# A change to a kernel

A Trainium2 kernel in raw Bass. Each change is traced through the code before it is run; then its result is given, and at the end why.

## The inputs

From the reference program:

~~~python
D_MODEL = 1024
BATCH = 1
SEQ = 256
DEPTH = 1
NSA_HEADS = 8
NSA_KV_GROUPS = 2
NSA_HPG = NSA_HEADS // NSA_KV_GROUPS
NSA_HEAD_DIM = 64
CMP_BLOCK = 32
CMP_STRIDE = 16
CMP_HIDDEN = 256
SLC_BLOCK = 64
SLC_COUNT = 16
WINDOW = 512
Q_BLOCK = 128
ROPE_THETA = 500000.0
ROPE_DIM = NSA_HEAD_DIM // 4
RET_HEADS = 4
RET_HEAD_DIM = 128
RET_CHUNK = 128
RET_ROT_BASE = 10000.0
MLP_HIDDEN = 4 * D_MODEL
NORM_EPS = 1e-6
NEG = -1e30
BIG = 1e30
NSA_Q_W = NSA_HEADS * NSA_HEAD_DIM
NSA_KV_W = NSA_KV_GROUPS * NSA_HEAD_DIM
RET_W = RET_HEADS * RET_HEAD_DIM
IN_SIZES = (NSA_Q_W, NSA_KV_W, NSA_KV_W, NSA_KV_W, NSA_KV_W, NSA_KV_W, NSA_KV_W, 3 * NSA_HEADS,
            RET_W, RET_W, RET_W, RET_W, D_MODEL, D_MODEL)
IN_WIDTH = sum(IN_SIZES)
MEM_LEN = 256
EPS = 1e-6
CHUNK = 64
SSD_D_INNER = D_MODEL
SSD_HEAD_DIM = 64
SSD_HEADS = SSD_D_INNER // SSD_HEAD_DIM
SSD_GROUPS = 2
SSD_STATE = 128
SSD_CONV = 4
SSD_CONV_CH = SSD_D_INNER + 2 * SSD_GROUPS * SSD_STATE
DT_MIN = 1e-3
def setup_inputs(seed=0):
    out = dict(first_inputs(seed))
    for name, value in second_inputs(seed + 1).items():
        if name != "x":
            out[name + "_2"] = value
    return out
def setup_inputs(seed=0):
    import zlib
    import numpy as np
    out = dict(_drawn_inputs(seed))
    spreads = {}
    factors = {'norm_mix': 2.808,
     'cmp_pos_k': 8.0,
     'cmp_pos_v': 2.811,
     'norm_mix_2': 2.838,
     'ssd_conv_b_2': 4.543,
     'ssd_norm_2': 5.445,
     'gla_b_a_2': 8.0,
     'gla_norm_2': 8.0,
     'norm_xattn_2': 8.0,
     'norm_mem_2': 8.0,
     'norm_ffn_2': 12.1,
     'norm_final_2': 8.011,
     'ssd_D_2': 8.0}
    for name, (base, spread) in spreads.items():
        noise = np.random.default_rng([zlib.crc32(name.encode()), seed]).standard_normal(out[name].shape)
        drawn = base * np.exp(spread * noise) if base else spread * noise
        out[name] = __import__('jax').numpy.asarray(drawn.astype(out[name].dtype))
    for name, factor in factors.items():
        out[name] = (out[name] * factor).astype(out[name].dtype)
    return out
~~~

## The kernel

This version passes the check below. Parts that the changes do not touch are left out, as marked.

~~~python
import math
from collections import deque, namedtuple
from contextlib import ExitStack
import numpy as np
import concourse.bass as bass
import concourse.mybir as mybir
F32 = mybir.dt.float32
F32R = mybir.dt.float32r
I32 = mybir.dt.int32
ALU = mybir.AluOpType
ACT = mybir.ActivationFunctionType
AX = mybir.AxisListType
P = 128
D = 1024
EPS = 1e-6
NEG = -1e30
RAW = 4
PARTS = 5
TILE = 1024
ROOM = 28100
NEVER = 1 << 30
CONSTS = dict(upper=128, after=128, causal=128, cmask=30, crow=2, inv=72, keep=256, strips=32, own=8, decay=1024)
COLS = dict(norm_mix=8, norm_mlp=8, norm_mix_2=8, ssd_norm_2=8, gla_norm_2=2, norm_xattn_2=8, norm_mem_2=8,
            norm_ffn_2=8, conv_w=48, conv_b=12, gla_b=4, pe_k=16, pe_v=16)
# ... lines 25 to 34 stand in the diff
    "y_sq", "y_sum", "y_rstd", "y_out", "yT_gain", "yT_hi", "yT", "la", "la_min", "la_ln", "bcum", "bexp", "qt", "kt",
    "klast", "khexp", "kh", "dec", "e2", "r", "o_sum", "o_rstd", "o_out", "oT2_hi", "oT2",
    "px_max", "px", "mk_hi", "mk_lo", "mv_hi", "qx_hi", "pxT_hi", "ox_hi", "last_row", "last_sum", "out_act", "out_rows",
)
Group = namedtuple("Group", "bank at use")
class Tile:
    def __init__(self, i, srcs, k, n, raw, h, l, load):
        self.i, self.srcs, self.k, self.n = i, srcs, k, n
        self.raw, self.h, self.l = raw, h, l
        self.slot, self.load = i % RAW, load
        self.release = None
def offsets(sizes):
    at, out = 0, {}
# ... lines 48 to 59 left out
        self.tensor, self.at = tensor, at
# ... lines 61 to 64 left out
def build(nc, a, out):
    with ExitStack() as ctx:
        def sbuf(name, shape, dt=F32):
            return ctx.enter_context(nc.sbuf_tensor(name, shape, dt))
        raws, parts = sbuf("raws", [P, RAW, TILE]), sbuf("parts", [P, PARTS, 2, TILE], F32R)
        consts, cols = sbuf("consts", [P, offsets(CONSTS)[1]]), sbuf("cols", [P, offsets(COLS)[1]])
        rows, posi = sbuf("rows", [P, offsets(ROWS)[1]]), sbuf("posi", [P, 2], I32)
        x, big = sbuf("x", [P, 2, D]), sbuf("big", [P, 2, D])
        w2k, w2v, wa2 = sbuf("w2k", [P, 2, 2, 64]), sbuf("w2v", [P, 2, 64]), sbuf("wa2", [80, 512])
        ident_, junk, half, ssq = sbuf("ident", [P, P]), sbuf("junk", [P, D]), sbuf("half", [P, 16]), sbuf("ssq", [P, 256])
        rows_rstd = sbuf("rows_rstd", [P, 256])
        final_col = sbuf("final_col", [P, 16])
        ident = ident_[:, :]
# ... lines 78 to 80 left out
        psum = ctx.enter_context(nc.psum_tensor("ps", [P, 8, 512], F32))
        s = {n: ctx.enter_context(nc.semaphore("s_" + n)) for n in SEMS}
        landed = [ctx.enter_context(nc.semaphore(f"s_landed{i}")) for i in range(RAW)]
        taken = [ctx.enter_context(nc.semaphore(f"s_taken{b}")) for b in range(8)]
# ... lines 85 to 88 left out
        const, col, row = table(consts, CONSTS), table(cols, COLS), table(rows, ROWS)
        early = offsets(CONSTS)[0]["decay"][0]
        upper, after = const("upper"), const("after")
# ... lines 92 to 102 left out
        xT = pair(0, 8)
# ... lines 104 to 108 left out
        rstd = [[v[:, t:t + 1] for t in range(2)] for v in rstd2]
        zsums = [[stat(1) for _ in range(2)] for _ in range(2)]
        zsq, zboth, zrstd = ([stat(1) for _ in range(2)] for _ in range(3))
        mlp_rstd, x_scale, x_minus = stat(2), stat(2), stat(2)
        gain2 = final_col[:, 8:16]
# ... lines 114 to 120 left out
        qkv = r1.take(2 * 1560).rearrange("p (t n) -> p t n", t=2)
# ... lines 122 to 130 left out
        sig1, w1k = chunks(sig1_all, 16), sig1_all.rearrange("p (j n) -> p j n", j=16)
# ... lines 132 to 152 left out
        w1v = f32(4096, 4096).rearrange("p (j n) -> p j n", j=16)
        rqT, rkT = (chunks(r1.take(1024), 4) for _ in range(2))
        RS = chunks(rqk_all[:, 0:1536], 4)
        decay = chunks(const("decay"), 4)
# ... lines 157 to 185 left out
        X = r2.take(2048).rearrange("p (t n) -> p t n", t=2)
# ... lines 187 to 206 left out
        mem = zs_all.rearrange("p (t n) -> p t n", t=2)
# ... lines 208 to 219 left out
        dst_of = {MIX: xT, MLP: xT, MIX2: xT, MEM: memT, XATTN: xT, FFN: xT}
        BLOCKS = [(t, q) for q in range(2) for t in range(2)]
        where = {}
# ... lines 223 to 225 left out
        def tensor(e):
            count, uses, fifo, seen = 0, [0] * 8, deque(range(8)), {}
            def need(sem, n):
                if seen.get(id(sem), 0) < n:
                    seen[id(sem)] = n
                    e.wait_ge(sem, n)
            def out_of(*names):
                for name in names:
                    need(taken[where[name].bank], where[name].use)
# ... lines 235 to 256 left out
            def weight(src, k, n, paired=False):
# ... lines 258 to 265 left out
                load = 16 * len(srcs) + (tiles[i - RAW].load if i >= RAW else 0)
# ... lines 267 to 273 left out
            def fm(name, w, c0, cn, hT, ready, first=0, paired=False):
                K = w.shape[0] // P
                for q0 in range(256 * first, cn, 256):
                    nb = min(256, cn - q0)
                    own = [weight(w[k0 * P:(k0 + 4) * P, c0 + q0:c0 + q0 + nb], 4, nb, paired) for k0 in range(0, K, 4)]
                    b = bank()
                    for c in range(0, nb, P):
                        ps = psum[:, b, 2 * c:2 * c + 256]
                        for k in range(K):
                            t = own[k // 4]
                            need(s["lo"], t.i + 1)
                            ready(k)
                            wh, wl = (v[:, k % 4, c:c + P] for v in (t.h, t.l))
                            e.matmul(ps, wh, hT[0][:, k, :], start=k == 0, stop=False)
                            e.matmul(ps, wh, hT[1][:, k, :], start=False, stop=False)
                            last = e.matmul(ps, wl, hT[0][:, k, :], start=False, stop=k == K - 1)
                            if c + P >= nb and k % 4 == 3 and k < K - 1:
                                t.release = done(last)
                        if c + P < nb:
                            yield
                    ends(last, (name, q0 // 256), b)
                    own[-1].release = count
                    yield
            def tm(name, w, c0, cn, hT, ready, ahead=False, first=0, depths=None):
                K = w.shape[0] // P
                depths = depths or [2] * (K // 2)
                for b0 in range(512 * first, cn, 512):
                    nb = min(512, cn - b0)
                    own = [bank(), bank()]
                    tile_at = lambda k0, deep: weight(w[k0 * P:(k0 + deep) * P, c0 + b0:c0 + b0 + nb], deep, nb)
                    asked = None
                    k0 = 0
                    for deep, next_deep in zip(depths, depths[1:] + [0]):
                        w_ = asked or tile_at(k0, deep)
                        asked = None
                        need(s["lo"], w_.i + 1)
                        for t in range(2):
                            ps, tok = psum[:, own[t], 0:nb], slice(t * P, t * P + P)
                            for k in range(k0, k0 + deep):
                                ready(k, t)
                                wh, wl = w_.h[:, k - k0, :], w_.l[:, k - k0, :]
                                e.matmul(ps, hT[0][:, k, tok], wh, start=k == 0, stop=False)
                                e.matmul(ps, hT[0][:, k, tok], wl, start=False, stop=False)
                                last = e.matmul(ps, hT[1][:, k, tok], wh, start=False, stop=k == K - 1)
                            if not next_deep:
                                ends(last, (name, b0 // 512, t), own[t])
                        w_.release = done(last) if next_deep else count
                        k0 += deep
                        if ahead and next_deep:
                            asked = tile_at(k0, next_deep)
                        yield
            fill = iter(())
# ... lines 326 to 348 left out
            def chain(*gens):
                for g in gens:
                    yield from g
            def run(*gens):
                for _ in chain(fill, *gens):
                    pass
            def turn(name, ins):
                b = bank()
                need(s["ident"], 16)
                for i, v in enumerate(ins):
                    last = e.transpose(psum[0:v.shape[1], b, i * P:(i + 1) * P], v, ident)
                ends(last, name, b)
            def turn_x(u, t, q):
                turn(("turn", u, t, q), [x[:, t, 512 * q + P * j:512 * q + P * j + P] for j in range(4)])
            def turn_mem(t, q):
                need(s["mem"], 16)
                turn(("turn", MEM, t, q), [mem[:, t, 512 * q + P * j:512 * q + P * j + P] for j in range(4)])
            def spread_rstd(n, u):
                b = bank()
                need(s["spread"], n)
                for t in range(2):
                    last = e.transpose(psum[:, b, t * P:t * P + P], rows_rstd[:, t * P:t * P + P], ident)
                ends(last, ("spread", u), b)
            def lead(first, hT, ready):
                own = [bank() for _ in first]
                for k0 in (0, 4):
                    for (name, q, w, c0), b in zip(first, own):
                        w_ = weight(w[k0 * P:(k0 + 4) * P, c0 + 256 * q:c0 + 256 * q + 256], 4, 256)
# ... lines 377 to 391 left out
            def after_residual(u, name, first):
                units = lead(first, xT, x_ready(u))
                for t in range(2):
                    out_of((name, 1, t))
                    turn_x(u, t, 1)
                    next(units)
                for _ in units:
                    pass
            def residual(u, name, gen):
                for n, _ in enumerate(gen):
                    if n == 5:
                        where["tail", u] = Group(None, count, None)
                    if n == 4:
                        for t in range(2):
# ... lines 406 to 412 stand in the diff
                zeros = junk[:, 0:P]
# ... lines 414 to 437 stand in the diff
            for t in range(2):
                turn(("qT", t), [two_heads(t, 2 * c) for c in range(4)])
            def hidden(i, w1, name):
                b = bank()
                need(s["win_end"], 2)
                need(s["windows"], i + 1)
                need(s[name], 64)
# ... lines 445 to 449 left out
            def hidden_T(i):
                b = bank()
                out_of(("hid", i))
                need(s["consts"], 16)
# ... lines 454 to 457 left out
            turn("kT", [two_heads(t, at) for at in (KS, KW) for t in range(2)])
            need(s["again"], 1)
            turn(("win", 0), [two_heads(t, KC + i) for i in range(2) for t in range(2)])
            step()
            turn(("win", 1), [two_heads(t, VC + i) for i in range(2) for t in range(2)])
            step()
            hidden(0, w1k, "w1k")
            step()
            hidden(1, w1v, "w1v")
# ... lines 467 to 472 left out
            need(s["w2k"], 32)
            ends(group(psum[:, b, 0:30], [(w2k[:, c, :, :].rearrange("p r d -> p (r d)"), hid[0][:, c, :])
# ... lines 475 to 478 left out
            need(s["w2v"], 16)
            ends(group(psum[0:120, b, 0:64], [(hid[1][:, c, :], w2v[:, c, :]) for c in range(2)]), "vc", b)
# ... lines 481 to 649 left out
            fill = chain(tm("z", w2, 0, 1024, xT, x_ready(MIX2)), fm("gq", w2, 2576, 512, xT, x_ready(MIX2)),
# ... lines 651 to 750 left out
            for t in range(2):
                b = bank()
                c0, c1 = 2 * t * 64, 2 * t * 64 + 64
# ... lines 754 to 793 left out
            fill = chain(fm("mk", wkv, 0, D, memT, x_ready(MEM)), tm("mv", wkv, D, D, memT, x_ready(MEM)))
# ... lines 795 to 846 left out
        def scalar(e):
# ... lines 848 to 854 left out
            def round_tile():
                nonlocal hi
                t = tiles[hi]
                e.wait_ge(landed[t.slot], t.load)
                if gives_back(hi):
                    e.wait_ge(s["pe"], gives_back(hi))
                e.activation(t.h, t.raw, ACT.Copy).then_inc(s["hi"], 1)
                hi += 1
# ... lines 863 to 880 left out
            def emptied(inst, name):
                inst.then_inc(taken[where[name].bank], 1)
            def out_of(name):
                e.wait_ge(taken[where[name].bank], where[name].use)
            def copy_out(dst, src, name, f=ACT.Copy, scale=None):
                full(name)
                emptied(e.activation(dst, src, f, scale=scaled(*scale) if scale else 1.0), name)
            nsum = 0
            def sum_of(v, t, q, u):
                nonlocal nsum
                if nsum >= 2:
                    e.wait_ge(s["sumsq"], nsum - 1)
                h = 512 * (nsum % 2)
                nsum += 1
                e.activation(junk[:, h:h + 512], v[:, t, 512 * q:512 * q + 512], ACT.Square, accum_out=sums[sq_of[u]][t][q],
                             scale=1 / 32).then_inc(s["sumsq"], 1)
            def rounds(u, q, eager=False, ts=(0, 1)):
                for t in ts:
                    name = ("turn", u, t, q)
                    if not eager or (t and u == XATTN):
                        full(name)
                    out_of(name)
                    e.activation(dst_of[u][0][:, 4 * q:4 * q + 4, t * P:t * P + P],
                                 chunks(big[:, t, 512 * q:512 * q + 512], 4), ACT.Copy).then_inc(s["xT_hi"], 1)
            def mixed(u, sig):
                for q in range(4):
                    full((("second", u), q))
                    e.wait_ge(s["mix"], 4 * u + q + 1)
                    e.activation(mixT[u][0][:, 2 * q:2 * q + 2, :], sig[:, 8 + 2 * q:10 + 2 * q, :], ACT.Copy).then_inc(s["mix_hi"], 1)
            def residual(name, u):
                for q in range(2):
# ... lines 912 to 916 left out
                    if u != "final":
                        rounds(u, q, q == 1)
                        if q:
                            until(where["turn", u, 1, 1].at + 1)
                        for t in range(2):
                            sum_of(x, t, q, u)
            def gates(sig, name):
                for q in range(8):
                    yield where[name, q].at + 2
# ... lines 926 to 957 stand in the diff
                    v = psum[:, where["qkv", blk, t].bank, :]
                    if blk == 0:
                        o = heads[:, t, 0:8, :].rearrange("p (h g) d -> p g h d", g=2)
                        v = v.rearrange("p (g h d) -> p g h d", g=2, d=64)
                    elif blk == 1:
                        o = qkv[:, t, 64 * KC:64 * KW].rearrange("p (n c) -> p n c", c=192)[:, :, 0:P]
                        v = v.rearrange("p (n c) -> p n c", c=P)
                    else:
                        o, v = qkv[:, t, 64 * KW:64 * NG + 24], v[:, 0:280]
                    copy_out(o, v, ("qkv", blk, t), scale=(MIX, t))
# ... lines 968 to 973 left out
            def tm_out(dst, name, blocks, u, f=ACT.Copy):
                for blk in range(blocks):
                    for t in range(2):
# ... lines 977 to 979 left out
                        e.activation(dst[:, t, 512 * blk:512 * blk + 512], psum[:, g.bank, :], f,
                                     scale=scaled(u, t)).then_inc(taken[g.bank], 1)
            def projections():
                yield from tm_out(rq, "rq", 1, MIX)
                yield from tm_out(rk, "rk", 1, MIX)
                yield from tm_out(rg, "rg", 1, MIX, ACT.Silu)
                yield from tm_out(rv, "rv", 1, MIX)
            put_behind(projections())
            for i in range(2):
                full(("win", i))
                A, T = (halves(v) for v in (win_a[i], psum[:, where["win", i].bank, :]))
                step(e.activation(A[0:64, :, :], T[0:64, :, 0::2], ACT.Copy))
                step(e.activation(A[64:P, 0, :], T[64:P, 1, 1::2], ACT.Copy))
                emptied(e.activation(A[64:P, 1, :], T[64:P, 0, 1::2], ACT.Copy), ("win", i))
# ... lines 994 to 997 left out
            e.dma_start(consts[:, early:], a["consts"][:, early:]).then_inc(s["decay"], 16)
            for t in range(2):
                out_of(("qkv", 2, t))
# ... lines 1001 to 1026 left out
            def scores(p):
# ... lines 1028 to 1034 left out
                for g in range(2):
                    S = halves(psum[:, where["S", p, g].bank, 0:2 * nk])
                    for br in range(2):
                        n = 2 * g + br
                        inst = e.activation(probs_of(p)[:, g, br, :], S[:, br, :], ACT.Exp, bias=nmax[:, p, n:n + 1],
                                            scale=0.125, accum_out=psums[:, p, n:n + 1])
# ... lines 1041 to 1056 left out
            for p in range(8):
# ... lines 1058 to 1068 left out
                if p in (5, 7):
                    t = (p - 5) // 2
                    full(("retT", t))
                    e.activation(retT[0][:, :, t * P:t * P + P], chunks(psum[:, where["retT", t].bank, :], 4),
                                 ACT.Copy).then_inc(s["retT_hi"], 1)
                if p % 4 == 3:
                    t = p // 4
                    full(("O", t))
                    e.activation(nsaT[0][:, :, t * P:t * P + P], chunks(psum[:, where["O", t].bank, :], 4),
                                 ACT.Copy).then_inc(s["oT_hi"], 1)
# ... lines 1079 to 1084 left out
            def up(q):
# ... lines 1086 to 1092 left out
                e.activation(ups[q % 4][0], r, ACT.Copy).then_inc(s["up_hi"], 1)
# ... lines 1094 to 1096 left out
            for q in range(2):
                for t in range(2):
                    e.wait_ge(s["z"], 2 * q + t + 1)
                    c = slice(512 * q, 512 * q + 512)
                    e.activation(z_squares[:, t, c], z[:, t, c], ACT.Square, accum_out=zsums[t][q], scale=1 / 32).then_inc(s["zsq"], 1)
# ... lines 1102 to 1105 left out
            def conv_in(q):
                full(("cv", q))
                out_of(("cv", q))
                for i in (2 * q, 2 * q + 1):
                    e.activation(cv[:, i, :], craw[:, i, 0:256], ACT.Identity, scale=cw[:, i, 0:1],
                                 bias=col("conv_b")[:, i:i + 1]).then_inc(s["conv_in"], 1)
# ... lines 1112 to 1121 left out
            for t in range(2):
                e.wait_ge(s["zrstd"], t + 1)
                e.activation(x[:, t, :], z[:, t, :], ACT.Copy, scale=rstd[sq_of[MIX2]][t]).then_inc(s["y"], 1)
            conv_in(2)
            e.wait_ge(s["rows"], 80)
# ... lines 1127 to 1148 left out
            e.activation(cs, psum[:, where["cs"].bank, 0:256], ACT.Copy).then_inc(s["cs_hi"], 1)
# ... lines 1150 to 1152 left out
            def seg(q):
# ... lines 1154 to 1169 left out
                for t in range(2):
                    out_of(("seg", q, 1))
                    e.activation(E(t, q), E(t, q), ACT.Exp, scale=-1.0).then_inc(s["decays"], 1)
# ... lines 1173 to 1180 left out
            def y_out(t, g):
                full(("yT", t, g))
                e.wait_ge(s["yT_gain"], 2 * g + t + 1)
                e.activation(yT[0][:, 4 * g:4 * g + 4, t * P:t * P + P], chunks(xs[:, t, 512 * g:512 * g + 512], 4),
                             ACT.Copy).then_inc(s["yT_hi"], 1)
# ... lines 1186 to 1203 left out
            e.activation(tmpg, bcum, ACT.Exp, scale=1 / 16).then_inc(s["bexp"], 1)
            e.activation(kt_, bcum, ACT.Exp, scale=-1 / 16).then_inc(s["bexp"], 1)
            until(where["la", 1].at + 5)
            e.wait_ge(s["klast"], 1)
            e.activation(kh, kh, ACT.Exp, scale=1 / 16).then_inc(s["khexp"], 1)
            e.activation(dec.unsqueeze(2), bcum.rearrange("p h (c n) -> p (h c) n", c=4)[:, :, 63:64], ACT.Exp,
                         scale=1 / 16).then_inc(s["dec"], 1)
# ... lines 1211 to 1216 left out
            e.dma_start(mem, a["mem_2"].rearrange("b (t p) d -> p (b t) d", p=P)).then_inc(s["mem"], 16)
            def o_T(j):
                full(("oT", j))
                e.wait_ge(taken[where["oT", j].bank], where["oT", j].use)
                t, c0 = j // 2, 4 * (j % 2)
                e.activation(oT[0][:, c0:c0 + 4, t * P:t * P + P], chunks(gr[:, t, 512 * (j % 2):512 * (j % 2) + 512], 4),
                             ACT.Copy).then_inc(s["oT2_hi"], 1)
# ... lines 1224 to 1239 left out
            def projections3():
                for q in range(4):
                    g = where["mk", q]
                    yield g.at + 1
                    e.wait_ge(taken[g.bank], g.use)
                    e.activation(mkT[0][:, 2 * q:2 * q + 2, :], mk[:, 2 * q:2 * q + 2, :], ACT.Copy).then_inc(s["mk_hi"], 1)
                for blk in range(2):
                    for t in range(2):
# ... lines 1248 to 1250 left out
                        e.activation(mv[0][:, t, 512 * blk:512 * blk + 512], psum[:, g.bank, :], ACT.Copy,
                                     scale=scaled(MEM, t)).then_inc(s["mv_hi"], 1)
            put_behind(projections3())
            for q in range(4):
                full(("qx", q))
                e.activation(qx[:, 2 * q:2 * q + 2, :], halves(psum[:, where["qx", q].bank, :]), ACT.Copy).then_inc(s["qx_hi"], 1)
# ... lines 1257 to 1267 left out
            def px_T(h):
                full(("pxT", h))
                e.activation(pxT[0][:, h, :, :], halves(psum[:, where["pxT", h].bank, :]), ACT.Copy).then_inc(s["pxT_hi"], 1)
            px_T(0)
            px_T(1)
            for h in range(4):
# ... lines 1274 to 1276 left out
                e.activation(oxT[0][:, 2 * h:2 * h + 2, :], halves(psum[:, where["ox", h].bank, :]),
                             ACT.Copy).then_inc(s["ox_hi"], 1)
            residual("xo", FFN)
            until(where["spread", FFN].at)
            for q in range(11):
# ... lines 1282 to 1288 left out
                e.activation(ups[q % 4][0], tmps[q % 4], ACT.Copy).then_inc(s["up_hi"], 1)
# ... lines 1290 to 1296 left out
            e.wait_ge(s["sumsq"], nsum - 1)
            e.activation(junk[:, 512:768], x[:, 1, 512:768], ACT.Square, accum_out=sums[sq_of["final"]][1][1],
                         scale=1 / 32).then_inc(s["sumsq"], 1)
            e.wait_ge(s["rstd"], 2 * nth_rstd["final"] + 1)
            e.wait_ge(s["last_row"], 2)
            e.activation(x[:, 0, 0:512], big[:, 0, 0:512], ACT.Copy, scale=rstd[sq_of["final"]][0]).then_inc(s["out_act"], 1)
# ... lines 1303 to 1307 left out
            e.activation(junk[:, 768:D], x[:, 1, 768:D], ACT.Square, accum_out=sum_D, scale=1 / 32).then_inc(s["sumsq"], 1)
            e.wait_ge(s["rstd"], 2 * nth_rstd["final"] + 2)
            e.activation(x[:, 1, 0:512], big[:, 1, 0:512], ACT.Copy, scale=rstd[sq_of["final"]][1]).then_inc(s["out_act"], 1)
# ... lines 1311 to 1314 left out
        def vector(e):
# ... lines 1316 to 1322 left out
            def rest_of_tile():
                nonlocal lo
                t = tiles[lo]
                e.wait_ge(s["hi"], lo + 1)
                e.tensor_tensor(t.l, t.raw, t.h.bitcast(F32), ALU.subtract).then_inc(s["lo"], 1)
                lo += 1
            def until(v):
                nonlocal behind_at
                while True:
# ... lines 1332 to 1334 left out
                    if behind_at <= tile_at:
                        behind_at = next(behind, NEVER)
                    else:
                        rest_of_tile()
            def put_behind(gen):
# ... lines 1340 to 1342 left out
                behind_at = next(behind, NEVER)
# ... lines 1344 to 1346 left out
            def emptied(inst, name):
                inst.then_inc(taken[where[name].bank], 1)
            def out_of(name):
                e.wait_ge(taken[where[name].bank], where[name].use)
            def bank_of(name):
                return psum[:, where[name].bank, :]
# ... lines 1353 to 1356 left out
            def stt(o, i, sc, i1, op0, op1):
                return e.scalar_tensor_tensor(out=o, in0=i, scalar=sc, in1=i1, op0=op0, op1=op1)
            def rest(src, dst, hi_sem, n, done_sem):
                e.wait_ge(s[hi_sem], n)
                tt(dst[1], src, dst[0].bitcast(F32), ALU.subtract).then_inc(s[done_sem], 1)
            def place(dst, c0, t):
                return [v[:, c0:c0 + 4, t * P:t * P + P] for v in dst]
            def block_of(t, q):
                return chunks(big[:, t, 512 * q:512 * q + 512], 4)
            def gains(u, q, eager=False):
                for t in range(2):
                    name = ("turn", u, t, q)
                    if not eager or (t and u == XATTN):
                        until(where[name].at)
                    e.wait_ge(s["pe"], where[name].at)
                    emptied(tt(block_of(t, q), chunks(bank_of(name), 4), bc(gain_of[u][:, 4 * q:4 * q + 4], 2, [P, 4, P]),
# ... lines 1373 to 1379 stand in the diff
                        c = slice(512 * q, 512 * q + 512)
                        until(where["tail", u].at if q and u != "final" else where[name, q, t].at)
                        e.wait_ge(s["pe"], where[name, q, t].at)
                        if factor is None:
                            inst = tt(x[:, t, c], bank_of((name, q, t)), x[:, t, c], ALU.add)
                        else:
                            e.wait_ge(s[factor_in], n + t + 1)
                            inst = stt(x[:, t, c], bank_of((name, q, t)), factor[:, t:t + 1], x[:, t, c], ALU.mult, ALU.add)
                        emptied(inst, (name, q, t))
                    if u != "final":
                        gains(u, q, q == 1)
                        rests(u, q)
                if u == MIX2:
                    e.wait_ge(s["rows"], 80)
# ... lines 1394 to 1397 left out
            def spread(u):
                name = ("spread", u)
                full(name)
                emptied(e.tensor_copy(rows_rstd[:, :], bank_of(name)[:, 0:256]), name)
# ... lines 1402 to 1404 left out
            def fm_out(dst, name, pairs):
                for q in range(pairs):
# ... lines 1407 to 1409 left out
                    tt(dst[:, 2 * q:2 * q + 2, :], halves(psum[:, g.bank, :]), rows_of(2), ALU.mult).then_inc(taken[g.bank], 1)
            def gated(u, sig):
                for q in range(4):
                    name = ("first", u), q
# ... lines 1414 to 1416 left out
                    g = sig[:, 2 * q:2 * q + 2, :]
                    emptied(tt(g, halves(bank_of(name)), g, ALU.mult), name)
            def mixed(u, sig):
                until(where[("first", u), 3].at + 1)
                for q in range(4):
                    g, f, name = sig[:, 8 + 2 * q:10 + 2 * q, :], sig[:, 2 * q:2 * q + 2, :], (("second", u), q)
                    full(name)
                    e.wait_ge(s["gates"], 8 * u + q + 5)
                    emptied(tt(g, halves(bank_of(name)), g, ALU.mult), name)
                    out_of(name)
# ... lines 1427 to 1442 stand in the diff
            MAGIC = 1.5 * 2.0 ** 23
            TOP = 3.1415925
            until(where["qkv", 0, 1].at)
            e.wait_ge(s["pos"], 16)
            step(e.tensor_copy(posf, posi[:, :]))
            settle()
            e.wait_ge(s["consts"], 16)
            for t in range(2):
                step(ts(ang[:, t, :], const("inv"), posf[:, t:t + 1], ALU.mult))
            for i, quarter in enumerate((0.0, 0.25)):
# ... lines 1453 to 1458 left out
                step(ts(turns, turns, MAGIC, ALU.subtract))
                settle()
                step(stt(red, turns, -C1, ang, ALU.mult, ALU.add))
                settle()
                step(stt(red, turns, -C2, red, ALU.mult, ALU.add))
                settle()
                step(stt(red, turns, -C3, red, ALU.mult, ALU.add))
# ... lines 1466 to 1470 left out
                until(where["qkv", 0, 1].at + 2)
            rotated = {"q_rot": 0, "r_rot": 0}
            def rotate(o1, o2, i1, i2, c, sn, shape, sem):
# ... lines 1474 to 1484 left out
                tt(o1, v[0], v[1], ALU.subtract).then_inc(s[sem], 1)
# ... lines 1486 to 1510 left out
            e.wait_ge(s["cols"], 16)
            for i, pe_col in enumerate(("pe_k", "pe_v")):
# ... lines 1513 to 1516 left out
                tt(win_b[i][:, 0:480].rearrange("p (j g c) -> p j g c", j=16, g=2), src,
                   col(pe_col).unsqueeze(2).unsqueeze(3).to_broadcast([P, 16, 2, 15]), ALU.add).then_inc(s["windows"], 1)
# ... lines 1519 to 1540 left out
            tt(pc2, pc2, bc(mxc, 2, [P, 16, 15]), ALU.subtract).then_inc(s["pc_sub"], 1)
# ... lines 1542 to 1583 left out
            for p in range(8):
# ... lines 1585 to 1594 left out
                if p in (2, 3):
                    for h in (2 * p - 4, 2 * p - 3):
                        full(("RS", h))
                        e.wait_ge(s["decay"], 16)
# ... lines 1599 to 1627 left out
            e.wait_ge(s["gain2"], 1)
# ... lines 1629 to 1661 left out
            stt(e_, dt_, -1.0, dt_, ALU.mult, ALU.min).then_inc(s["soft_e"], 1)
# ... lines 1663 to 1666 left out
            tt(sel, ident[:, 0:16], ident[:, 32:48], ALU.add).then_inc(s["sel"], 1)
# ... lines 1668 to 1683 left out
            stt(a3, dt3, -1.0, bc(Aexp, 1, [P, 2, 16]), ALU.mult, ALU.mult).then_inc(s["a"], 1)
# ... lines 1685 to 1722 left out
            def y_part(t, g):
# ... lines 1724 to 1728 left out
                if t:
                    x1 = X[:, 1, c]
# ... lines 1731 to 1746 left out
            def y_T(t, g):
# ... lines 1748 to 1754 left out
                tt(l_, v, h_.bitcast(F32), ALU.subtract).then_inc(s["yT"], 1)
                e.sem_inc(taken[where[name].bank], 1)
# ... lines 1757 to 1792 left out
            stt(tmpg, la, -1.0, la, ALU.mult, ALU.min).then_inc(s["la_min"], 1)
# ... lines 1794 to 1803 left out
            stt(gq, gq, P ** -0.5, tmpg, ALU.mult, ALU.mult).then_inc(s["qt"], 1)
# ... lines 1805 to 1808 left out
            tt(by_chunk(kh), by_chunk(bcum)[:, :, 63:64].to_broadcast([P, 16, 64]), by_chunk(bcum),
               ALU.subtract).then_inc(s["klast"], 1)
# ... lines 1811 to 1824 left out
            def o_T(j):
                t, c0, name = j // 2, 4 * (j % 2), ("oT", j)
                o = gr[:, t, 512 * (j % 2):512 * (j % 2) + 512]
                full(name)
                gain = col("gla_norm_2").unsqueeze(1).unsqueeze(3).to_broadcast([P, 2, 2, P])
# ... lines 1830 to 1852 left out
            def projections3():
                for q in range(4):
# ... lines 1855 to 1857 left out
                    tt(keys, halves(psum[:, g.bank, :]), rows_of(2), ALU.mult).then_inc(taken[g.bank], 1)
                    yield g.at + 2
                    rest(keys, [v[:, 2 * q:2 * q + 2, :] for v in mkT], "mk_hi", q + 1, "mk_lo")
                for blk in range(2):
                    for t in range(2):
# ... lines 1863 to 1865 left out
                        e.wait_ge(s["rstd"], 2 * nth_rstd[MEM] + t + 1)
                        stt(mv[1][:, t, c], psum[:, g.bank, :], rstd[sq_of[MEM]][t], mv[0][:, t, c].bitcast(F32),
                            ALU.mult, ALU.subtract).then_inc(taken[g.bank], 1)
# ... lines 1869 to 1875 left out
            for h in range(4):
# ... lines 1877 to 1880 left out
                e.wait_ge(s["x_scale"], 2)
# ... lines 1882 to 1912 left out
            name, gain = ("down", 1), row("norm_final_2")
            e.wait_ge(s["rstd"], 2 * nth_rstd[FFN] + 2)
# ... lines 1915 to 1920 left out
            for t in range(2):
                out_of((name, 0, t))
                tt(big[:, t, 0:512], x[:, t, 0:512], gain[:, 0:512], ALU.mult).then_inc(s["last_row"], 1)
# ... lines 1924 to 1926 left out
            e.wait_ge(s["rstd"], 2 * nth_rstd["final"] + 1)
            out_of((name, 1, 0))
            stt(x[:, 0, 512:D], x[:, 0, 512:D], rstd[sq_of["final"]][0], gain[:, 512:D], ALU.mult, ALU.mult).then_inc(s["out_rows"], 1)
            out_of((name, 1, 1))
            tt(big[:, 1, 512:768], part, gain[:, 512:768], ALU.mult).then_inc(s["last_row"], 1)
            full("last")
            emptied(stt(rest_, bank_of("last")[:, 0:256], rstd[sq_of[FFN]][1], rest_, ALU.mult, ALU.add), "last")
            e.wait_ge(s["rstd"], 2 * nth_rstd["final"] + 2)
            e.wait_ge(s["last_row"], 3)
            ts(part, big[:, 1, 512:768], rstd[sq_of["final"]][1], ALU.mult).then_inc(s["out_rows"], 1)
            out_of("last")
            stt(rest_, rest_, rstd[sq_of["final"]][1], gain[:, 768:D], ALU.mult, ALU.mult).then_inc(s["out_rows"], 1)
            assert lo == len(tiles)
        block.vector(vector)
        def gpsimd(e):
# ... lines 1942 to 1951 left out
            def normed(after_, order):
                for t in range(2):
                    s0, s1 = sums[sq_of[after_]][t]
                    e.wait_ge(s["sumsq"], 4 * sq_of[after_] + order[t])
                    step(e.tensor_scalar(rstd[sq_of[after_]][t], s0, s1, EPS, ALU.add, ALU.add))
                    rsqrt(rstd[sq_of[after_]][t], "rstd")
            def spread(u, r, after):
                if after:
                    e.wait_ge(taken[where[after].bank], where[after].use)
                for t in range(2):
                    e.tensor_copy(rows_rstd[:, t * P:t * P + P], r[t].to_broadcast([P, P])).then_inc(s["spread"], 1)
# ... lines 1963 to 1966 left out
            normed(MIX, (2, 4))
            e.wait_ge(s["rstd"], 2)
            spread(MIX, rstd[sq_of[MIX]], None)
# ... lines 1970 to 1972 left out
            e.dma_start(final_col[:, 0:8], a["norm_final"].rearrange("(c p) -> p c", p=P),
                        allow_slow_non_contiguous=True).then_inc(s["final_col"], 16)
            for h in range(2):
                e.dma_start(w2k[:, :, h, :], a["cmp_k_w2"][0].rearrange("(c p) n -> p c n", p=P)).then_inc(s["w2k"], 16)
            e.dma_start(w2v[:, :, :], a["cmp_v_w2"][0].rearrange("(c p) n -> p c n", p=P)).then_inc(s["w2v"], 16)
            for i in range(2):
                c = slice(256 * i, 256 * i + 256)
                e.dma_start(wa2[64 * i:64 * i + 16, c], a["gla_w_a2_2"][0][:, c]).then_inc(s["wa2"], 16)
            e.wait_ge(s["final_col"], 16)
            e.wait_ge(s["cols"], 16)
            e.tensor_tensor(gain2, final_col[:, 0:8], col("norm_mix_2"), ALU.mult).then_inc(s["gain2"], 1)
            for t in range(2):
                e.wait_ge(s["ret_sq"], 4 * t + 4)
                rsqrt_mean(rrs[:, 4 * t:4 * t + 4], rss[:, 4 * t:4 * t + 4], P, "ret_rstd")
            for name in ROWS:
                v = a[name] if name.startswith("norm_final") else a[name][0]
                e.dma_start(row(name), v.partition_broadcast(P)).then_inc(s["rows"], 16)
            normed(MLP, (3, 4))
            for t in range(2):
# ... lines 1992 to 1998 stand in the diff
            e.memset(craw[:, :, 0:3], 0.0).then_inc(s["pad"], 1)
            for t in range(2):
                s0, s1 = sums[sq_of[MIX2]][t]
                r, sq, both, rr = rstd[sq_of[MIX2]][t], zsq[t], zboth[t], zrstd[t]
                e.wait_ge(s["sumsq"], 4 * sq_of[MIX2] + 3 + t)
                step(e.tensor_scalar(r, s0, s1, EPS, ALU.add, ALU.add))
                settle()
# ... lines 2006 to 2008 left out
                e.wait_ge(s["zsq"], 3 + t)
# ... lines 2010 to 2015 left out
                e.tensor_tensor(rr, rr, r, ALU.mult).then_inc(s["zrstd"], 1)
            e.wait_ge(s["zrstd"], 2)
            spread(MIX2, zrstd, ("sig", 7))
# ... lines 2019 to 2036 left out
            e.wait_ge(s["rstd"], 2 * nth_rstd[MEM] + 2)
            spread(MEM, rstd[sq_of[MEM]], ("sig2", 7))
            normed(XATTN, (3, 4))
            e.wait_ge(s["rstd"], 2 * nth_rstd[XATTN] + 2)
            for v, f in ((x_scale, 1 / 16), (x_minus, -1 / 16)):
                e.tensor_scalar(v, rstd2[sq_of[XATTN]], f, None, ALU.mult).then_inc(s["x_scale"], 1)
            normed(FFN, (3, 4))
            e.wait_ge(s["rstd"], 2 * nth_rstd[FFN] + 2)
            spread(FFN, rstd[sq_of[FFN]], ("mk", 3))
            of, n = sums[sq_of["final"]], 4 * sq_of["final"]
            before_0, before_1, before_D = last_sums
            e.wait_ge(s["sumsq"], n + 2)
# ... lines 2049 to 2051 left out
            e.wait_ge(s["sumsq"], n + 3)
            r = rstd[sq_of["final"]][0]
            step(e.tensor_tensor(r, of[0][1], before_0, ALU.add))
            settle()
            e.tensor_tensor(r, r, half[:, 0:1], ALU.pow).then_inc(s["rstd"], 1)
            e.wait_ge(s["sumsq"], n + 4)
            step(e.tensor_tensor(before_D, of[1][1], before_1, ALU.add))
            settle()
            e.wait_ge(s["sumsq"], n + 5)
            r = rstd[sq_of["final"]][1]
            step(e.tensor_tensor(r, sum_D, before_D, ALU.add))
            settle()
            e.tensor_tensor(r, r, half[:, 0:1], ALU.pow).then_inc(s["rstd"], 1)
# ... lines 2065 to 2072 stand in the diff
                    before = tiles[t.i - RAW]
# ... lines 2074 to 2080 stand in the diff
                if n is not None:
                    name, to, w1 = ("w1k", w1k, a["cmp_k_w1"][0]) if n < 4 else ("w1v", w1v, a["cmp_v_w1"][0])
                    j = 4 * (n % 4)
                    e.dma_start(to[:, j:j + 4, :], w1[j * P:(j + 4) * P, :].rearrange("(k p) n -> p k n", p=P)).then_inc(s[name], 16)
            o = out.rearrange("b (t p) d -> p (b t) d", p=P)
            for t, n in ((0, 1), (1, 3)):
                e.wait_ge(s["out_rows"], n)
                e.dma_start(o[:, t, 512:D], x[:, t, 512:D]).then_inc(s["out"], 16)
            e.wait_ge(s["out"], 64)
        block.sync(sync)
def shape_constants():
# ... lines 2092 to 2102 left out
    v["decay"] = np.concatenate([np.where(rel >= 0, np.exp(g * np.maximum(rel, 0)), 0.0) * P ** -0.5 for g in lg], 1)
# ... lines 2104 to 2118 left out
WEIGHTS = ["x", "w_in", "cmp_k_w1", "cmp_k_w2", "cmp_v_w1", "cmp_v_w2", "w_proj_a", "w_proj_b", "w_out", "w_up",
# ... lines 2120 to 2122 left out
def kernel(**inputs):
# ... lines 2124 to 2128 left out
    cols = {n: by_column(get[n]) for n in ("norm_mix", "norm_mlp", "norm_mix_2", "ssd_norm_2", "gla_norm_2",
# ... lines 2130 to 2147 left out
~~~

## The check

Each version is built for the chip and then run in the instruction-level simulator with its race detector on. The run must end, and the outputs must be finite and agree with the reference within bounds. A version can fail by a data race, a semaphore race, a deadlock, NaN or inf, wrong values, a read of memory that it has not written, or a refusal by the build. The simulator fills memory that was never written with NaN and refuses most reads of bytes that still belong to an earlier tile.

## Change 1, to the kernel above

~~~diff
--- before.py
+++ after.py
@@ -25,10 +25,10 @@
 ROWS = dict(norm_final=1024, norm_final_2=1024, ssd_dt_bias_2=16, ssd_A_log_2=16, ssd_D_2=16)
 MIX, MLP, MIX2, MEM, XATTN, FFN = range(6)
 SEMS = (
-    "x00", "x01", "x10", "x11", "gain", "ident", "consts", "decay", "cols", "rows", "pos", "w1k", "w1v", "w2k", "w2v", "wa2", "mem", "out",
+    "x_first", "x_second", "x01", "x11", "ident", "consts", "decay", "cols", "rows", "pos", "w1k", "w1v", "w2k", "w2v", "wa2", "mem", "out",
     "pe", "hi", "lo",
     "act_step", "dve_step", "pool_step",
-    "final_col", "gain2", "sumsq", "zsq", "rstd", "z", "zrstd", "mlp_rstd", "x_scale", "spread", "xT_hi", "xT", "y",
+    "final_col", "gain2", "sumsq", "zsq", "rstd", "z", "zrstd", "mlp_rstd", "x_scale", "spread", "first_hi", "xT_hi", "xT", "y",
     "zeros", "red", "trig", "q_rot", "r_rot", "gsig", "again", "no_keys", "win_end", "windows", "pc_sub", "pc_exp", "pc", "nmax", "weighed",
     "ret_sq", "ret_rstd", "ret", "oT_hi", "retT_hi", "gates", "mix", "mix_hi", "mixT", "up", "up_hi", "upT",
     "pad", "conv_in", "conv", "silu", "gated", "Aexp", "dt", "soft_e", "soft_exp", "soft_sq", "soft", "a", "a_twice", "narrow", "sel", "cs_hi", "decays", "X", "Xd", "E",
@@ -406,7 +406,9 @@
                             out_of((name, 0, t))
                             turn_x(u, t, 0)
             def x_ready(u):
-                return lambda k, t=1: need(s["xT"], 4 * u + (1 if k < 4 else 3) + t)
+                return lambda k, t=1: need(s["xT"], 4 * (u - 1) + (1 if k < 4 else 3) + t)
+            def first_ready(k, t=1):
+                out_of(("turn", MIX, k))
             def mixed_ready(u):
                 return lambda k, t=1: need(s["mixT"], 4 * u + k // 2 + 1)
             def idle(n):
@@ -414,24 +416,28 @@
                 for _ in range(n):
                     group(psum[:, fifo[0], 0:P], [(zeros, zeros)])
             need(s["zeros"], 1)
-            def x_half(q):
-                for t in range(2):
-                    need(s[f"x{t}{q}"], 16)
-                    turn_x(MIX, t, q)
+            def x_quarter(q, *loads):
+                for load in loads:
+                    need(s[load], 16)
+                for k in (2 * q, 2 * q + 1):
+                    turn(("turn", MIX, k), [x[:, t, P * k:P * k + P] for t in range(2)])
             idle(6)
-            x_half(0)
-            idle(5)
+            x_quarter(0, "x_first")
+            idle(3)
             w_in = a["w_in"][0]
-            units = tm("qkv", w_in, 0, 512, xT, x_ready(MIX), depths=[1, 1, 2, 2, 2])
+            units = tm("qkv", w_in, 0, 512, xT, first_ready, depths=[1, 1, 1, 1, 2, 2])
+            next(units)
+            x_quarter(1, "x_second")
             next(units)
             next(units)
-            x_half(1)
+            x_quarter(2, "x01", "x11")
+            x_quarter(3)
             run(units)
-            run(tm("qkv", w_in, 0, 1304, xT, x_ready(MIX), first=1))
+            run(tm("qkv", w_in, 0, 1304, xT, first_ready, first=1))
             spread_rstd(2, MIX)
-            fill = chain(*(tm(name, w_in, c0, 512, xT, x_ready(MIX), True)
+            fill = chain(*(tm(name, w_in, c0, 512, xT, first_ready, True)
                            for name, c0 in (("rq", 1304), ("rk", 1816), ("rg", 2840), ("rv", 2328))),
-                         fm("sig", w_in, 3352, 2048, xT, x_ready(MIX)))
+                         fm("sig", w_in, 3352, 2048, xT, first_ready))
             step(4)
             need(s["q_rot"], 2)
             two_heads = lambda t, at: qkv[:, t, 64 * at:64 * at + P]
@@ -926,32 +932,38 @@
                     out_of((name, q))
                     v = sig[:, 2 * q:2 * q + 2, :]
                     e.activation(v, v, ACT.Sigmoid).then_inc(s["gates"], 1)
-            xin = a["x"].rearrange("b (t p) d -> p (b t) d", p=P)
-            e.dma_start(x[:, 0, 0:512], xin[:, 0, 0:512]).then_inc(s["x00"], 16)
-            e.dma_start(cols[:, 0:8], a["cols"][:, 0:8]).then_inc(s["gain"], 16)
+            e.dma_start(ident, a["ident"]).then_inc(s["ident"], 16)
+            e.dma_start(cols[:, :], a["cols"]).then_inc(s["cols"], 16)
             def scaled(u, t):
                 if u == MIX2:
                     e.wait_ge(s["zrstd"], t + 1)
                     return zrstd[t]
                 e.wait_ge(s["rstd"], 2 * nth_rstd[u] + t + 1)
                 return rstd[sq_of[u]][t]
-            rounds(MIX, 0, True, (0,))
-            round_tile()
-            rounds(MIX, 0, True, (1,))
+            def first_rounds(q):
+                for k in (2 * q, 2 * q + 1):
+                    e.wait_ge(s["pe"], where["turn", MIX, k].at)
+                    e.activation(xT[0][:, k, :], psum[:, where["turn", MIX, k].bank, 0:256], ACT.Copy,
+                                 scale=col("norm_mix")[:, k:k + 1]).then_inc(s["first_hi"], 1)
+            e.wait_ge(s["cols"], 16)
+            first_rounds(0)
             round_tile()
             round_tile()
-            e.dma_start(cols[:, 8:], a["cols"][:, 8:]).then_inc(s["cols"], 16)
+            first_rounds(1)
             round_tile()
-            rounds(MIX, 1, True)
             round_tile()
+            first_rounds(2)
+            first_rounds(3)
+            round_tile()
+            for load in ("x_first", "x_second", "x01"):
+                e.wait_ge(s[load], 16)
             for q in range(2):
-                e.wait_ge(s[f"x0{q}"], 16)
                 sum_of(x, 0, q, MIX)
             round_tile()
             e.dma_start(posi[:, :], a["pos"]).then_inc(s["pos"], 16)
             e.dma_start(consts[:, 0:early], a["consts"][:, 0:early]).then_inc(s["consts"], 16)
+            e.wait_ge(s["x11"], 16)
             for q in range(2):
-                e.wait_ge(s[f"x1{q}"], 16)
                 sum_of(x, 1, q, MIX)
             def qkv_out(blk):
                 for t in range(2):
@@ -1373,7 +1385,7 @@
                                ALU.mult), name)
             def rests(u, q, ts=(0, 1)):
                 for t in ts:
-                    rest(block_of(t, q), place(dst_of[u], 4 * q, t), "xT_hi", 4 * u + 2 * q + t + 1, "xT")
+                    rest(block_of(t, q), place(dst_of[u], 4 * q, t), "xT_hi", 4 * (u - 1) + 2 * q + t + 1, "xT")
             def residual(name, u, factor=None, factor_in=None, n=0):
                 for q in range(2):
                     for t in range(2):
@@ -1427,16 +1439,21 @@
                     tt(g, g, f, ALU.add).then_inc(s["mix"], 1)
                     rest(g, [v[:, 2 * q:2 * q + 2, :] for v in mixT[u]], "mix_hi", 4 * u + q + 1, "mixT")
             e.memset(junk[:, 0:P], 0.0).then_inc(s["zeros"], 1)
-            e.wait_ge(s["gain"], 16)
-            gains(MIX, 0, True)
-            rests(MIX, 0, (0,))
-            rest_of_tile()
-            rests(MIX, 0, (1,))
+            def first_rests(q):
+                for k in (2 * q, 2 * q + 1):
+                    name = ("turn", MIX, k)
+                    e.wait_ge(s["first_hi"], k + 1)
+                    emptied(stt(xT[1][:, k, :], bank_of(name)[:, 0:256], col("norm_mix")[:, k:k + 1],
+                                xT[0][:, k, :].bitcast(F32), ALU.mult, ALU.subtract), name)
+            first_rests(0)
             rest_of_tile()
             rest_of_tile()
-            gains(MIX, 1, True)
+            first_rests(1)
             rest_of_tile()
-            rests(MIX, 1)
+            rest_of_tile()
+            first_rests(2)
+            first_rests(3)
+            rest_of_tile()
             C1 = 6.28125
             C2 = float(np.float32(np.round((2 * math.pi - C1) * 2.0 ** 18) / 2.0 ** 18))
             C3 = float(np.float32(2 * math.pi - C1 - C2))
@@ -1992,7 +2009,7 @@
                 r = rstd[sq_of[MLP]][t]
                 e.wait_ge(s["rstd"], 2 * nth_rstd[MLP] + t + 1)
                 e.tensor_tensor(mlp_rstd[:, t:t + 1], r, r, ALU.mult).then_inc(s["mlp_rstd"], 1)
-            e.wait_ge(s["xT"], 4 * MIX2 + 4)
+            e.wait_ge(s["xT"], 4 * MIX2)
             for i, c0 in enumerate((5648, 2560)):
                 e.dma_start(narrow[:, :, 16 * i:16 * i + 16],
                             a["w_in_2"][0][:, c0:c0 + 16].rearrange("(k p) n -> p k n", p=P)).then_inc(s["narrow"], 16)
@@ -2065,8 +2082,7 @@
         block.gpsimd(gpsimd)
         def sync(e):
             xin = a["x"].rearrange("b (t p) d -> p (b t) d", p=P)
-            e.dma_start(ident, a["ident"]).then_inc(s["ident"], 16)
-            e.dma_start(x[:, 1, 0:512], xin[:, 1, 0:512]).then_inc(s["x10"], 16)
+            e.dma_start(x[:, :, 0:256], xin[:, :, 0:256]).then_inc(s["x_first"], 16)
             w1_behind = {7: 0, 9: 1, 11: 2, 12: 3, 17: 4, 18: 5, 19: 6, 21: 7}
             for t in tiles:
                 if t.i >= RAW:
@@ -2074,7 +2090,9 @@
                     e.wait_ge(s["lo"], before.i + 1)
                 for to, v in t.srcs:
                     e.dma_start(to, v).then_inc(landed[t.slot], 16)
-                if t.i == 2:
+                if t.i == 1:
+                    e.dma_start(x[:, :, 256:512], xin[:, :, 256:512]).then_inc(s["x_second"], 16)
+                if t.i == 3:
                     for half_ in range(2):
                         e.dma_start(x[:, half_, 512:], xin[:, half_, 512:]).then_inc(s[f"x{half_}1"], 16)
                 n = w1_behind.get(t.i)
~~~

### Trace

1. The hunks in order.
- SEMS: `x00`, `x10`, `gain` leave; `x_first`, `x_second`, `first_hi` enter. The number of semaphores is unchanged.
- PE: `x_ready` counts from `4 * (u - 1)`; new `first_ready(k)` waits on `taken`; `x_quarter` replaces `x_half`; the first `tm` has depths `[1,1,1,1,2,2]`.
- ACT: DMAs of `ident` and all `cols`; `first_rounds` writes `xT[0]` straight from PSUM; waits before `sum_of` change.
- DVE: `rests` counts from `u - 1`; `first_rests` writes `xT[1]` and empties the bank.
- Pool: the wait on `xT` becomes `4 * MIX2`.
- SP: three stages of `x` loads, behind tiles 1 and 3.

2. Coverage of `x`. `x_quarter(q)` transposes `x[:, t, P*k:P*k+P]` for k = 2q, 2q+1. Quarter 0 reads columns 0:256, loaded under `x_first`. Quarter 1 reads 256:512, under `x_second`. Quarters 2 and 3 read 512:1024 of both t, after `x01` and `x11`. Each semaphore has one DMA and reaches 16, which is the full count the Trainium skill's DMA page asks for. `x11` and `x01` still come from `s[f"x{half_}1"]`.

3. Bank trace. The body of `bank()` is left out; the printed names show a FIFO of 0..7 whose users end through `ends`. Taking the return to be at `ends`, turns 0 and 1 take banks 0, 1; `own` takes 2, 3; turns 2, 3 take 4, 5; turns 4, 5 take 6, 7; turns 6, 7 take 0, 1 again, with use 2. Turn 6 then needs `taken[0] >= 1`, given by `first_rests(0)`. That was issued without depending on turn 6, so no cycle forms. `own` stays out of the FIFO until `qkv` block 0 ends.

4. Does `first_ready` order both halves of xT? DVE waits `first_hi >= k + 1`, increased by the ACT write of `xT[0][:, k, :]`. DVE then writes `xT[1][:, k, :]`, and `emptied` increments `taken`. PE's `out_of(("turn", MIX, k))` therefore sees both. For k = 0 the value is taken[0] >= 1, for k = 6 it is taken[0] >= 2. Could another increment meet it? A later use of the bank must first pass the wait for the previous emptying, so increments on each `taken` are serial. ACT itself does not increment it for these names, so one use gives one increment.

5. PSUM collisions. ACT reads bank 0 only after `s["pe"]` reaches the `at` of turn 0, and DVE reads it only after `first_hi`. PE writes it again only after `taken`. ACT moving to turn 1 while DVE reads turn 0 uses two banks. The condition in the Trainium skill's PSUM page, that engines stay off one bank and quadrant together, holds. `idle(3)` writes `fifo[0]`, bank 2, before `own` starts there with `start=True`; both are TensorE in order, and nobody reads the idle result.

6. Start-up as a deadlock question. SP issues `x_first`, tiles 0 and 1, `x_second`, tiles 2 and 3, `x01`, `x11`; no tile below RAW = 4 waits. ACT issues `ident` and `cols` first. PE does turns 0, 1, then tile 0, needing lo 1. ACT: `first_rounds(0)`, tiles 0, 1. DVE: `first_rests(0)`, tiles 0, 1. PE passes tile 0, does turns 2, 3, then tile 1 (lo 2) and tile 2 (k = 2, lo 3). ACT's `first_rounds(1)` needs turn 3, which needs only lo 1: available. ACT then rounds 2 and 3, and DVE follows, giving lo 4. PE does turns 4 to 7 and tile 3. ACT's `first_rounds(2)`, `(3)` and tile 4 follow, DVE the same.

7. The sixth tile. The depths sum to 8 but now make six tiles. PE needs lo 6 for k = 6, 7. ACT has five explicit `round_tile` calls, then one more after `sum_of(x, 0, ...)`. Tile 5 reuses part 0, so it waits for tile 0's release, which PE signals before quarter 1. DVE has five explicit calls and then `until(where["qkv", 0, 1].at)`. The threshold lines in `until` are left out. It has to process every tile that feeds the group awaited, and tile 5's reuse point is tile 0's release, far below that `at`. Since `lo` also advances through this call for all later blocks, nothing printed blocks it. `weight` with k = 1, n = 512 needs 512 of 1024 elements, as before.

8. Tile numbers shift by one for everything later, so `w1_behind` fires one tile earlier in program terms. `w1k` lies in `sig1_all`, and `w1v` at `f32(4096, 4096)`, while `pair(0, 8)` for xT covers two halves of 2048, which is 0:4096. No earlier printed user holds either region; `sig` is written only in the later fill. Earlier arrival closes harmlessly on the printed lines.

9. `junk` holds the PE zeros in 0:128, and `sum_of` writes junk 0:512. ACT reaches `sum_of` after `first_rounds(3)`, whose PE wait on turn 7 comes after both idles. MATMULs complete in program order by the Trainium skill's TensorE page, so the zeros are no longer read.

10. Sums. `sum_of(x, 0, 0)` reads 0:512 and needs `x_first`, `x_second`; `(0, 1)` needs `x01`; the t = 1 pair adds `x11`. All four are waited for. Sum order remains t0q0, t0q1, t1q0, t1q1, matching `normed(MIX, (2, 4))`.

11. Counts. MIX now adds nothing to `xT_hi` or `xT`. MLP: waits 1..4, from rounds q, t in order. MIX2: 5..8; Pool waits 8, previously 12. MEM: 9..12, XATTN 13..16, FFN 17..20. `rests` uses the same offset, and rounds still increment once per call. Each wait equals the old one minus 4, so the Pool condition still covers all of MIX2.

12. Operands. ACT takes `scale` as a [P,1] column, after the `cols` wait; DVE `stt` takes the same column, ordered through `first_hi`. It has one PSUM input and one SBUF tensor input, within the one-PSUM-input rule of the PSUM page. Output is a 4-byte type in SBUF. Arithmetic: hi = round(gain·x), lo = gain·x − hi, the same split as the old route through `big`. Layout: input t fills columns t·128, and `xT[0][:, k, :]` is 256 tokens in that order. No reader of MIX's `big` is printed; MLP's `gains` writes it before its readers.

13. Removed names. Printed uses of `gain`, `x00`, `x10` and the four-part MIX turn names have all gone. Omitted lines cannot be judged.

14. The riskiest new access is PE's read of xT for MIX under `taken` instead of `xT`; it closes on `emptied(stt(xT[1][:, k, :] ...), name)` behind `e.wait_ge(s["first_hi"], k + 1)`. The next is DVE's tile 5, left to `until`. No printed line leads to a fault, so the forecast is a pass.

Verdict before the run: it passes the check (chance of passing: 86 in 100).

### Result

The version passed the check. It also gave the right result on a Trainium2 chip.

## Why change 1 passed

A near version failed with a data race:

~~~text
PsumBankConflict: PSUM bank conflict (core 0): DVE READ(ps) and the earlier Activation READ(ps) both use PSUM bank 0, partitions 0-31, and nothing orders them: the earlier instruction is Activation instruction #4 and engine DVE is only synchronized with Activation instructions through #3.
Prior Instruction I-7090 : ACT Activation out=[dt.float32r@room_r_set+256:[[28100, 128], [1, 256]]] in=[dt.float32@ps_set+256:[[4096, 128], [1, 256]], 0, dt.float32@cols_set+1:[[154, 128], [1, 1]], 0] func=ActivationFunctionType.Copy  update:S[s_first_hi]++1
[cut]
~~~

From that version to this one (the hunks that bear on the fault; 2 others are left out):

~~~diff
--- before.py
+++ after.py
@@ -420,5 +420,6 @@
                 for load in loads:
                     need(s[load], 16)
-                turn(("turn", MIX, q), [x[:, t, 256 * q + P * c:256 * q + P * c + P] for c in range(2) for t in range(2)])
+                for k in (2 * q, 2 * q + 1):
+                    turn(("turn", MIX, k), [x[:, t, P * k:P * k + P] for t in range(2)])
             idle(6)
             x_quarter(0, "x_first")
@@ -941,9 +942,7 @@
                 return rstd[sq_of[u]][t]
             def first_rounds(q):
-                b = where["turn", MIX, q].bank
-                e.wait_ge(s["pe"], where["turn", MIX, q].at)
                 for k in (2 * q, 2 * q + 1):
-                    c = 256 * (k % 2)
-                    e.activation(xT[0][:, k, :], psum[:, b, c:c + 256], ACT.Copy,
+                    e.wait_ge(s["pe"], where["turn", MIX, k].at)
+                    e.activation(xT[0][:, k, :], psum[:, where["turn", MIX, k].bank, 0:256], ACT.Copy,
                                  scale=col("norm_mix")[:, k:k + 1]).then_inc(s["first_hi"], 1)
             e.wait_ge(s["cols"], 16)
@@ -1442,13 +1441,9 @@
             e.memset(junk[:, 0:P], 0.0).then_inc(s["zeros"], 1)
             def first_rests(q):
-                b = where["turn", MIX, q].bank
                 for k in (2 * q, 2 * q + 1):
-                    c = 256 * (k % 2)
+                    name = ("turn", MIX, k)
                     e.wait_ge(s["first_hi"], k + 1)
-                    inst = stt(xT[1][:, k, :], psum[:, b, c:c + 256], col("norm_mix")[:, k:k + 1],
-                               xT[0][:, k, :].bitcast(F32), ALU.mult, ALU.subtract)
-                    inst.then_inc(s["first"], 1)
-                e.wait_ge(s["first"], 2 * q + 2)
-                e.sem_inc(taken[b], 1)
+                    emptied(stt(xT[1][:, k, :], bank_of(name)[:, 0:256], col("norm_mix")[:, k:k + 1],
+                                xT[0][:, k, :].bitcast(F32), ALU.mult, ALU.subtract), name)
             first_rests(0)
             rest_of_tile()
~~~

The easiest place to break was two engines in one PSUM bank. ACT and DVE both read the raw transposes, and DVE waits only `e.wait_ge(s["first_hi"], k + 1)`, so it starts on k as soon as ACT has finished k, while ACT may go on to k + 1. That is safe only if k + 1 lies in another bank. The code ensures it with `turn(("turn", MIX, k), ...)`: each k makes its own call of `bank()`, so by the bank order of step 3 k and k + 1 lie in different banks, and both engines read columns 0:256 of them.

The near version put k = 2q and 2q + 1 in one bank, at columns 0 and 256. The message names ACT instruction #4, which reads `ps_set+256` and writes `room_r_set+256`: k = 1, in bank 0. DVE was ordered only through #3, likely the ACT read of k = 0, so the DVE read is likely that of k = 0. Disjoint columns do not help. The message objects to two reads of one bank and partitions, and the Trainium skill's PSUM page says that a VectorE read beside a ScalarE read on one bank and quadrant collides.

PE's side holds through `emptied(stt(xT[1][:, k, :] ...), name)`: `taken` rises after both halves of xT are written and the bank is free, so `out_of(("turn", MIX, k))` serves as data wait and as bank release.

The trace in hindsight. The forecast was right. Step 5 decided it: "ACT moving to turn 1 while DVE reads turn 0 uses two banks" is exactly what the near version lacked. Step 4 gives PE's half.

Step 11 is false in "rounds still increment once per call": `rounds` increments `xT_hi` once per t, so twice per default call and four times per u. The ranges it lists (MLP 1..4, MIX2 5..8) are right.

Steps 3, 7 and 8 rested on left-out bodies (`bank`, `until`, `weight`, parts of the layout). The pass settles for the simulator the doubt about tile 5 and the earlier w1 loads; the correct result on the chip was reported separately.

To carry over. When two engines read PSUM in turn and the second follows the first by one item, check that neighbouring items lie in different banks; disjoint columns of one bank do not keep the reads apart.
